# A change to a kernel

A Trainium2 kernel in raw Bass. Each change is traced through the code before it is run; then its result is given, and at the end why.

## The inputs

From the reference program:

~~~python
D_MODEL = 2048
BATCH = 1
SEQ = 512
DEPTH = 1
DEC_BATCH = 8
DEC_SEQ = 8
PAST_LEN = 4096
PAGE_SIZE = 128
HEAD_DIM = 128
N_Q_HEADS = 8
N_KV_HEADS = 2
ATTN_W = N_Q_HEADS * HEAD_DIM
KV_W = N_KV_HEADS * HEAD_DIM
LRU_W = D_MODEL // 2
N_LRU_BLOCKS = 8
LRU_BLOCK = LRU_W // N_LRU_BLOCKS
CONV_W = 4
LRU_C = 8.0
MIX_W = ATTN_W + LRU_W
IN_W = ATTN_W + 2 * KV_W + 2 * LRU_W
D_FF = 4 * D_MODEL
WINDOW = 128
ATTN_BLOCK = WINDOW
N_BUCKETS = 32
MAX_DISTANCE = 128
N_META = 16
EPS = 1e-6
kernel_name = "hymba_griffin_swa_sink_hybrid_step"
_drawn_inputs = setup_inputs
def setup_inputs(seed: int = 0) -> dict:
    key = jax.random.key(seed)
    ks = jax.random.split(key, 32)
    f32 = jnp.float32
    def nrm(k, shape, scale):
        return jax.random.normal(k, shape, f32) * scale
    kv_buf = min(WINDOW, PAST_LEN)
    u = jax.random.uniform(ks[15], (DEPTH, LRU_W), f32, 0.9, 0.999)
    a0 = u ** (1.0 / LRU_C)
    lru_lambda = jnp.log(a0) - jnp.log1p(-a0)
    return {
        "x_prompt": nrm(ks[0], (BATCH, SEQ, D_MODEL), 1.0),
        "x_sample": nrm(ks[1], (DEC_BATCH, DEC_SEQ, D_MODEL), 1.0),
        "cache_k_win": nrm(ks[2], (DEPTH, DEC_BATCH, kv_buf, N_KV_HEADS, HEAD_DIM), 1.0),
        "cache_v_win": nrm(ks[3], (DEPTH, DEC_BATCH, kv_buf, N_KV_HEADS, HEAD_DIM), 1.0),
        "state_conv": nrm(ks[4], (DEPTH, DEC_BATCH, CONV_W - 1, LRU_W), 1.0),
        "state_lru": nrm(ks[5], (DEPTH, DEC_BATCH, LRU_W), 0.5),
        "meta_tokens": nrm(ks[6], (N_META, D_MODEL), 1.0),
        "norm_mix_g": 1.0 + nrm(ks[7], (DEPTH, D_MODEL), 0.02),
        "w_in": nrm(ks[8], (DEPTH, D_MODEL, IN_W), D_MODEL ** -0.5),
        "conv_w": nrm(ks[9], (DEPTH, CONV_W, LRU_W), CONV_W ** -0.5),
        "conv_b": nrm(ks[10], (DEPTH, LRU_W), 0.01),
        "w_gate_a": nrm(ks[11], (DEPTH, N_LRU_BLOCKS, LRU_BLOCK, LRU_BLOCK), LRU_BLOCK ** -0.5),
        "b_gate_a": nrm(ks[12], (DEPTH, LRU_W), 0.01),
        "w_gate_x": nrm(ks[13], (DEPTH, N_LRU_BLOCKS, LRU_BLOCK, LRU_BLOCK), LRU_BLOCK ** -0.5),
        "b_gate_x": nrm(ks[14], (DEPTH, LRU_W), 0.01),
        "lru_lambda": lru_lambda,
        "attn_sinks": nrm(ks[16], (DEPTH, N_Q_HEADS), 1.0),
        "rel_bias": nrm(ks[17], (N_BUCKETS, N_Q_HEADS), 0.5),
        "attn_out_g": 1.0 + nrm(ks[18], (DEPTH, ATTN_W), 0.02),
        "rec_out_g": 1.0 + nrm(ks[19], (DEPTH, LRU_W), 0.02),
        "w_out": nrm(ks[20], (DEPTH, MIX_W, D_MODEL), MIX_W ** -0.5),
        "norm_mlp_g": 1.0 + nrm(ks[21], (DEPTH, D_MODEL), 0.02),
        "w_up": nrm(ks[22], (DEPTH, D_MODEL, D_FF), D_MODEL ** -0.5),
        "w_down": nrm(ks[23], (DEPTH, D_FF, D_MODEL), D_FF ** -0.5),
        "final_norm_g": 1.0 + nrm(ks[24], (D_MODEL,), 0.02),
    }
def setup_inputs(seed=0):
    import zlib
    import numpy as np
    out = dict(_drawn_inputs(seed))
    spreads = {}
    factors = {'b_gate_a': 24.069,
     'b_gate_x': 8.0,
     'attn_sinks': 8.0,
     'attn_out_g': 72.186,
     'rec_out_g': 68.452,
     'norm_mlp_g': 13.315,
     'final_norm_g': 22.616}
    for name, (base, spread) in spreads.items():
        noise = np.random.default_rng([zlib.crc32(name.encode()), seed]).standard_normal(out[name].shape)
        drawn = base * np.exp(spread * noise) if base else spread * noise
        out[name] = __import__('jax').numpy.asarray(drawn.astype(out[name].dtype))
    for name, factor in factors.items():
        out[name] = (out[name] * factor).astype(out[name].dtype)
    return out
~~~

## The kernel

This version passes the check below. Parts that the changes do not touch are left out, as marked.

~~~python
from contextlib import ExitStack
import numpy as np
import concourse.bass as bass
from concourse import mybir
F32 = mybir.dt.float32
F32R = mybir.dt.float32r
ALU = mybir.AluOpType
ACT = mybir.ActivationFunctionType
AX = mybir.AxisListType
P = 128
D_MODEL = 2048
SEQ = 512
META = 16
DEC_B = 8
DEC_T = 8
HEADS = 8
KV = 2
GQ = HEADS // KV
WINDOW = 128
LRU_W = 1024
NB = LRU_W // P
CONV_W = 4
HIST = CONV_W - 1
D_FF = 4 * D_MODEL
BUCKETS = 32
EPS = 1e-6
TP = META + SEQ
TS = DEC_B * DEC_T
T = TP + TS
HALF = T // 2
TA = T - META
HA = TA // 2
KT = D_MODEL // P
BANK = 512
SEQ_S = HIST + DEC_T
CONV_IN = HIST + TP + DEC_B * SEQ_S
LT = CONV_IN - HIST
LH = LT // 2
# ... lines 39 to 44 stand in the diff
SLABS_QKV = (HEADS + 2 * KV) * 2
SLABS_IN = SLABS_REC + SLABS_QKV
SLABS_OUT = KT * 2
S_OUT = SLABS_IN
SLABS = SLABS_IN + SLABS_OUT
G_OUT = 2 * NB + HEADS + 2 * KV
G_MLP = G_OUT + 2 * KT
NORM_X, NORM_ALL = (0, T), (META, TA)
NORM_HALF = [(0, HA), (HA, HA)]
SCALE = 128 ** -0.5
MASKED = -1e30
GY = 384
GYR = 16
GELU_C = float(np.sqrt(2.0 / np.pi))
GELU_K = 0.044715 ** 0.5
_COLS = [("g_mix", KT), ("conv_w", CONV_W * NB), ("conv_b", NB), ("b_a", NB), ("b_x", NB), ("lam", NB),
         ("g_att", HEADS), ("g_rec", NB), ("g_mlp", KT), ("g_fin", KT), ("sink_p", HEADS), ("sink_s", KV),
         ("h0", NB * DEC_B * HIST), ("hist", (NB + 1) * DEC_B * HIST)]
COL = {}
_at = 0
for _n, _w in _COLS:
# ... lines 66 to 71 stand in the diff
UP = D_FF // (2 * P)
DEPTH = KT // 2
DOWN = UP + DEPTH - 1
TILES2 = UP + DOWN
QSLOTS = DEPTH + 1
HW = HA
CW = 4 * HW
def window(v):
    if v < UP:
        return list(range(DEPTH))
    t = v - UP
    return list(range(max(0, t - DEPTH + 1), min(t + 1, UP)))
UP_SLOT = [8, 0, 1, 5, 2, 3, 4, 6]
EARLY = 4
TURN = 4
def quad_at(v, j):
    return UP_SLOT[j] if v < UP else (DEPTH - 1 + j) % QSLOTS
def quad_number(v, j):
    return j if v < UP else DEPTH + j
SUMMED = range(1, DEPTH + 1)
def diffs_before(n):
    return 3 * (n - sum(DEPTH + j < n for j in SUMMED))
FIN_BANKS = [(3, 1), (7, 5)]
X_OPERAND = [0, 1, 2, 5, 4, 3, 6]
SEEDED = [1, 2, 5, 6]
W_FREED = [5, 6, 7, 3]
W_AT = [0]
for _v in range(TILES2):
# ... lines 100 to 104 left out
for _v in range(TILES2):
# ... lines 106 to 108 left out
    elif _t > UP:
# ... lines 110 to 126 left out
        self.eng, self.sem, self.base, self.k = eng, sem, 0, 0
# ... lines 128 to 135 left out
def hymba_layer(nc, weights, x_t, params, consts, rel_bias, onehot, gy_mask, w_gates, cache_kt, cache_v,
# ... lines 137 to 158 left out
    blocks_at = region(6 * SLAB * 4)
    t2_at = region(SLAB * 4)
    pairs_at = region(3 * 2 * SLAB * 4)
# ... lines 162 to 168 left out
    ring_at = blocks_at + 3 * SLAB * 4
    w_raw = sb("w_raw", [RAW, SLAB], F32, ring_at)
    ring_at += RAW * SLAB * 4
    w_hi = [sb(f"w_hi{i}", [SLAB_K, P], F32R, ring_at + SLAB * 4 * o) for i, o in enumerate((2, 1, 5, 6))]
    w_lo = [sb(f"w_lo{i}", [SLAB_K, P], F32R, ring_at + SLAB * 4 * o) for i, o in enumerate((3, 4, 0, 7))]
    par = small("par", [NPAR])
# ... lines 175 to 185 left out
    blk = sb("blk", [6, SLAB], F32, blocks_at)
    w_t2 = sb("w_t2", [SLAB], F32, t2_at)
    w_pair = sb("w_pair", [3, 2, SLAB_K, P], F32R, pairs_at)
# ... lines 189 to 222 left out
    x_raw = sb("x_raw", [KT, T], F32, reg_x)
# ... lines 224 to 233 left out
    hs = sb("hs", [LT], F32, reg_x + 8 * LB)
    kv = sb("kv", [2 * KV, T], F32, reg_x + (KT - 2 * KV) * TILE)
    at = reg_x
    v_tok = sb("v_tok", [6, KV, P], F32, at)
    bias_s = sb("bias_s", [2, KV, P + TS], F32, at + 6144)
    q_s = sb("q_s", [KV, 2 * P], F32, at + 6144 + 3072)
    bias_p = sb("bias_p", [HEADS, 2 * P], F32, at + 6144 + 3072 + 2048)
    assert 19456 + 8192 <= (KT - 2 * KV) * TILE and 9 * LB <= (KT - 2 * KV) * TILE
    rec = sb("rec", [NB, T], F32, reg_h)
    q = sb("q", [HEADS, T], F32, reg_h + NB * TILE)
    ck = sb("ck", [DEC_B, KV, P], F32, reg_a)
    cv = sb("cv", [DEC_B, KV, P], F32, reg_a + 8192)
    probs = [sb("probs0", [GQ, 2 * P], F32, at + 19456), sb("probs1", [GQ, 2 * P], F32, at + 19456 + 4096),
             sb("probs2", [GQ, 2 * P], F32, reg_a + 8 * TILE)]
    probs_t = sb("probs_t", [2, GQ, P], F32, reg_a + 8 * TILE + 4096)
    assert 16384 <= 8 * TILE
    half_out = sb("half_out", [T], F32, stage_at)
    oneh = sb("oneh", [GY], F32, reg_h + NB * TILE)
    relb = sb("relb", [HEADS], F32, reg_h + NB * TILE + 4 * GY)
    gym = sb("gym", [GY], F32, reg_h + NB * TILE + 4 * GY + 32)
    gy = sb("gy", [GY], F32, reg_h + NB * TILE + 8 * GY + 32)
    ps = ctx.enter_context(nc.psum_tensor("ps", [P, 8, BANK], F32))
    def sem(name):
        return ctx.enter_context(nc.semaphore(name))
    raw_landed = [sem(f"raw_landed{i}") for i in range(RAW)]
    x_landed = [sem(f"x_landed{i}") for i in range(8)]
    h_landed = [sem(f"h_landed{i}") for i in range(4)]
    par_landed = sem("par_landed")
# ... lines 262 to 267 stand in the diff
    hi_ready = sem("hi_ready")
    lo_ready = sem("lo_ready")
    slab_used = sem("slab_used")
    group_out = sem("group_out")
    xhi_ready = sem("xhi_ready")
    xlo_ready = sem("xlo_ready")
    rec_lo_ready = sem("rec_lo_ready")
    x_squared = sem("x_squared")
    x_added = sem("x_added")
    sums_ready = sem("sums_ready")
    root_ready = sem("root_ready")
    var_ready = sem("var_ready")
    diag_ready = sem("diag_ready")
    spread_ready = sem("spread_ready")
    sp_atanh = sem("sp_atanh")
    rb_ready = sem("rb_ready")
    gy_ps_ready = sem("gy_ps_ready")
    gy_ready = sem("gy_ready")
    sp_exp = sem("sp_exp")
    sp_ready = sem("sp_ready")
    hist_ready = sem("hist_ready")
    pads_ready = sem("pads_ready")
    tap0_ready = sem("tap0_ready")
    conv_ready = sem("conv_ready")
    xr_kept = sem("xr_kept")
    gates_ready = sem("gates_ready")
    g_squared = sem("g_squared")
    g_poly = sem("g_poly")
# ... lines 296 to 357 left out
    def col(name, i=0, n=1):
        a = COL[name][0]
        return par[:, a + i:a + i + n]
    def dcol(name, i):
        return par[:, bass.ds(i + COL[name][0], 1)]
# ... lines 363 to 394 left out
        return quad_in[:, 0, :, :] if EARLY < n < DEPTH and n % 2 else diff[:, :, :]
    def quad_formed(v):
        if v == UP - 12:
            return DEPTH
        if UP <= v < 2 * UP - 1:
            return DEPTH + v - UP + 1
        return None
    def upper_formed(v):
        if v == UP - 12:
            return DEPTH
        if UP + 2 <= v < 2 * UP - 1:
            return DEPTH + v - UP + 1
        return None
    def diff_formed(v):
        if v == UP - 1:
            return DEPTH + 1
        return None if v == UP else quad_formed(v)
    def blk_wait(eng, v, b):
        eng.wait_ge(blk_landed[(4 * v + b) % 6], 16 * ((4 * v + b) // 6 + 1))
    block = ctx.enter_context(nc.Block())
    @block.sync
    def _(sp):
        def raw_load(i, slot, wait):
            if wait:
                sp.wait_ge(hi_ready, i * RAW + (slot - 1))
                sp.wait_ge(lo_ready, i * RAW + (slot - 1))
            sp.dma_start(w_raw[:, slot, :], weights_v[i, slot]).then_inc(raw_landed[slot], 16)
        weights_v = weights.rearrange("(i j) p n -> i j p n", j=RAW)
# ... lines 423 to 439 stand in the diff
        x_load(7)
        sp.dma_start(gate_w[:, :, :], w_gates[0]).then_inc(gate_landed, 16)
        with sp.Fori(2, SLABS // RAW) as i:
            for j in range(RAW):
                raw_load(i, j, True)
        def w_load(v, b):
            if v >= TILES2:
                return
            g = 4 * v + b
            if g >= 6:
                vo, bo = divmod(g - 6, 4)
                sp.wait_ge(wl_ready, 7 * vo + W_FREED[bo])
            elif g == 3:
                sp.wait_ge(hi_ready, SLABS)
                sp.wait_ge(lo_ready, SLABS)
            elif g == 5:
                sp.wait_ge(slab_used, SLABS)
            n = P * P * len(window(v))
            at = W_AT[v] + b * n
            sp.dma_start(w_block(v, b), w_mlp[at:at + n].rearrange("(p n) -> p n", p=P)).then_inc(blk_landed[g % 6], 16)
        def home_flat(v):
            return home(v).rearrange("p b n -> p (b n)")
        def store_hid(v):
            sp.wait_ge(hid_squared, v + 1)
            sp.dma_start(hid_dram[v], home_flat(v)).then_inc(home_stored[HOME[v]], 16)
        def store_sum(v):
            sp.wait_ge(evac, EV[v + 1])
# ... lines 467 to 562 left out
    def _(pe):
        def products(slot, k, buf, kk, first, last, meta=False):
            c0, width = (0, HALF) if meta else (META, HA)
            wh, wl = w_hi[slot][:, k, :], w_lo[slot][:, k, :]
            for part, (w, lo) in enumerate(((wh, 0), (wh, 1), (wl, 0))):
                for half in range(2):
                    ins = nc.tensor.matmul(ps[:, 2 * buf + half, 0:width], w,
                                           act_tile(lo, kk)[:, c0 + half * width:c0 + (half + 1) * width],
                                           start=first and part == 0, stop=last and part == 2)
            return ins
        def slab(s, slot, buf, k0, first, last, ready=None, meta=False):
            pe.wait_ge(hi_ready, s + 1)
            pe.wait_ge(lo_ready, s + 1)
            for k in range(SLAB_K):
                if ready is not None:
                    ready(k)
                ins = products(slot, k, buf, k0 + k, first and k == 0, last and k == SLAB_K - 1, meta)
            ins.then_inc(slab_used, 1)
        def group(g, s, slot, buf, meta=False):
            pe.wait_ge(group_out, g - 1)
            slab(s, slot, buf, 0, True, False, meta=meta)
            slab(s + 1, slot + 1, buf, 8, False, True, meta=meta)
        def token_sums(*parts, cols=NORM_ALL, bank=7):
            for t, c in enumerate(norm_blocks(cols)[0]):
                for j, part in enumerate(parts):
                    ins = nc.tensor.matmul(ps[:, bank, BANK - 8 + t:BANK - 7 + t], part[:, c:c + P], ones[:, 0:1],
                                           start=j == 0, stop=j == len(parts) - 1)
            ins.then_inc(sums_ready, 1)
        def spread(n, width=TA, bank=5):
            pe.wait_ge(diag_ready, n + 1)
            for i, c in enumerate(range(0, width, BANK)):
                w = min(BANK, width - c)
                ins = nc.tensor.matmul(ps[:, bank + i, 0:w], ones, diag[:, c:c + w], start=True, stop=True)
            ins.then_inc(spread_ready, 1)
        def spread_half(src, bank):
            nc.tensor.matmul(ps[:, bank, 0:HW], ones, src, start=True, stop=True).then_inc(spread_ready, 1)
        def xready(k):
            pe.wait_ge(xhi_ready, k + 1)
            pe.wait_ge(xlo_ready, k + 1)
        def gates(n):
            pe.wait_ge(conv_ready, n + 1)
            pe.wait_ge(gate_landed, (n + 1) * 16)
            for gi in range(2):
                for half in range(2):
# ... lines 607 to 613 stand in the diff
                token_sums(acc, cols=NORM_X)
            xready(k)
            if k == KT - 6:
                pe.wait_ge(rel_landed, 48)
                nc.tensor.matmul(ps[0:HEADS, 4, 0:GY], relb[0:BUCKETS, :], oneh[0:BUCKETS, :],
                                 start=True, stop=True).then_inc(gy_ps_ready, 1)
            for b in range(2):
                s = k // SLAB_K * 2 + b
# ... lines 622 to 627 stand in the diff
        spread(0, T)
        pe.wait_ge(group_out, 1)
        slab(4, 0, 0, 0, True, False, meta=True)
        pe.wait_ge(rb_ready, 1)
        pe.wait_ge(gy_ready, 1)
        gates(0)
        slab(5, 1, 0, 8, False, True, meta=True)
        group(3, 6, 2, 1)
        gates(1)
        with pe.Fori(2, NB) as n:
            group(n * 2, n * 4, 0, 0, meta=True)
            group(n * 2 + 1, n * 4 + 2, 2, 1)
            gates(n)
        with pe.Fori(0, KV) as j:
            group(j * 2 + 2 * NB, j * 4 + SLABS_REC, 0, 0, meta=True)
            group(j * 2 + 2 * NB + 1, j * 4 + SLABS_REC + 2, 2, 1, meta=True)
        g0, s0 = 2 * NB + 2 * KV, SLABS_REC + 4 * KV
        pe.wait_ge(group_out, g0 - 1)
        slab(s0, 0, 0, 0, True, False)
        pe.wait_ge(rec_added, NB)
        token_sums(acc)
        pe.wait_ge(group_out, 2 * NB + 2 * KV)
        pe.wait_ge(tanh_x, NB)
        for b in range(SEQ // P):
            for g in range(KV):
                i = b * KV + g
                nc.tensor.transpose(ps[:, 4 + i // 4, (i % 4) * P:(i % 4 + 1) * P],
                                    kv[:, KV + g, META + b * P:META + (b + 1) * P], ident)
# ... lines 656 to 763 left out
        def bank_free(v, i):
# ... lines 765 to 767 left out
            elif v >= UP and i in SEEDED:
                pe.wait_ge(seeded, 4 * (v - UP) + SEEDED.index(i) + 1)
            elif i == 0:
                pe.wait_ge(s1_ready, v)
            elif i == 2:
# ... lines 773 to 832 left out
                ins = nc.tensor.matmul(ps[:, 7, at:at + 1], src[:, c:c + P], ones[:, 0:1], start=opens and t == 0, stop=True,
                                       skip_group_check=True)
            return ins
        pe.wait_ge(fin_squared, 8)
        column_sums(fin_last[:, 0, :], 0, True)
        pe.wait_ge(fin_summed, 1)
        column_sums(fin_sum[:, 0, :], 0)
        column_sums(fin_sum[:, 1, :], 1)
        pe.wait_ge(fin_squared, 9)
        column_sums(fin_last[:, 2, :], 1)
        pe.wait_ge(fin_squared, 10)
        column_sums(fin_last[:, 3, :], 1)
        pe.wait_ge(fin_squared, 11)
        column_sums(fin_last[:, 1, :], 0).then_inc(sums_ready, 1)
        for half in (1, 0):
            pe.wait_ge(diag_ready, 6 - half)
            for bank in FIN_BANKS[half]:
                spread_half(fin_diag[:, half, :], bank)
    @block.scalar
    def _(act):
        def w_high(s, slot, free=True):
            act.wait_ge(raw_landed[slot % RAW], s * 8 + (16 - 8 * (slot % RAW)))
            if free:
                act.wait_ge(slab_used, s - (RING - 1))
            nc.scalar.activation(w_hi[slot][:, :, :], w_raw[:, slot % RAW, :].rearrange("p (k n) -> p k n", k=SLAB_K),
                                 ACT.Copy).then_inc(hi_ready, 1)
        def root(n, blocks=5, at=nrm):
            act.wait_ge(var_ready, n + 1)
# ... lines 861 to 867 stand in the diff
        def square_x(k):
            if k >= 3:
# ... lines 870 to 876 stand in the diff
            if k == KT - 1:
                square_x(k)
# ... lines 879 to 887 stand in the diff
        act.wait_ge(gy_ready, 1)
        act.dma_start(gy_dram.ap(), gy[0:HEADS, :].rearrange("h (o y) -> h o y", o=1).to_broadcast([HEADS, GYR, GY]))\
            .then_inc(gy_stored, 16)
        def tap0(n):
            act.wait_ge(group_out, n * 2 + 1)
            act.wait_ge(hist_ready, n + 1)
            nc.scalar.activation(xc[:, :], xp[:, 0:LT], ACT.Identity, bias=dcol("conv_b", n),
                                 scale=dcol("conv_w", n)).then_inc(tap0_ready, 1)
        def square_rec(n):
            act.wait_ge(rec_ready, n + 1)
            if not isinstance(n, int):
                act.wait_ge(rec_added, n)
            nc.scalar.activation(sq[:, 0, META:T], live_at(rec_f, n), ACT.Square).then_inc(rec_squared, 1)
        def gelu_and_gates(n):
            act.wait_ge(group_out, n * 2 + 2)
            nc.scalar.activation(gel_t[:, :], gel[:, :], ACT.Square, scale=GELU_K).then_inc(g_squared, 1)
            act.wait_ge(g_poly, n + 1)
            nc.scalar.activation(gel_t[:, :], gel_t[:, :], ACT.Tanh, scale=GELU_C).then_inc(g_tanh, 1)
        def gates(n):
            act.wait_ge(gates_ready, n + 1)
            if isinstance(n, int):
                act.wait_ge(sp_ready, 1)
            nc.scalar.activation(t_a[:, :].rearrange("p (h n) -> p h n", h=2), ps[:, 4:6, 0:LH], ACT.Tanh,
                                 bias=half_b[:, 0, bass.ds(n, 1)], scale=0.5).then_inc(tanh_a, 1)
            nc.scalar.activation(t_x[:, :].rearrange("p (h n) -> p h n", h=2), ps[:, 6:8, 0:LH], ACT.Tanh,
                                 bias=half_b[:, 1, bass.ds(n, 1)], scale=0.5).then_inc(tanh_x, 1)
            act.wait_ge(tanh_a, n + 1)
            nc.scalar.activation(t_a[:, :], t_a[:, :], ACT.Tanh, bias=sp2[:, bass.ds(n, 1)],
# ... lines 916 to 918 left out
        def rec_block(n):
            def high(i):
                w_high(n * 4 + i, i % RING)
# ... lines 922 to 943 left out
        for i in range(8):
            w_high(SLABS_REC + 4 + i, i % RING)
# ... lines 946 to 960 left out
        nc.scalar.activation(v_tok[:, 1:5, :, :].rearrange("p b g d -> p (b g d)").rearrange("p (c n) -> p c n", c=2),
                             ps[:, 4:6, :], ACT.Copy).then_inc(v_copied, 1)
        nc.scalar.activation(v_tok[0:META, 0, :, :], ps[0:META, 6, 0:KV * P].rearrange("p (g d) -> p g d", g=KV),
                             ACT.Copy).then_inc(v_copied, 1)
        nc.scalar.activation(v_tok[0:TS, 5, :, :], ps[0:TS, 7, 0:KV * P].rearrange("p (g d) -> p g d", g=KV),
                             ACT.Copy).then_inc(v_copied, 1)
# ... lines 967 to 969 left out
        with act.Fori(SLABS_REC // 4 + KV, SLABS_IN // 4 - 1) as j:
            for i in range(4):
                w_high(j * 4 + 4 + i, i)
# ... lines 973 to 988 left out
        def pt_copy(u):
# ... lines 990 to 993 left out
            if kind == "prompt" and i > 0:
                nc.scalar.activation(probs_t[:, :, :, :], ps[:, 0:2, :].rearrange("p c (h n) -> p c h n", h=GQ),
                                     ACT.Copy).then_inc(pt_copied, 1)
            elif kind == "prompt":
                nc.scalar.activation(probs_t[0:META, 0, :, :], ps[0:META, 0, :].rearrange("p (h n) -> p h n", h=GQ),
                                     ACT.Copy).then_inc(act_step, 1)
                nc.scalar.activation(probs_t[:, 1, :, :], ps[:, 1, :].rearrange("p (h n) -> p h n", h=GQ),
                                     ACT.Copy).then_inc(pt_copied, 1)
            else:
                nc.scalar.activation(probs_t[:, 0, 0, :], ps[:, 0, 0:P], ACT.Copy).then_inc(act_step, 1)
                nc.scalar.activation(probs_t[0:TS, 1, 0, :], ps[0:TS, 1, 0:P], ACT.Copy).then_inc(pt_copied, 1)
        def out(u):
            kind, i, g = UNITS[u]
            act.wait_ge(o_ready, u + 1)
            if kind == "prompt":
                nc.scalar.activation(q[:, g * GQ:(g + 1) * GQ, META + i * P:META + (i + 1) * P],
                              ps[:, 2 + u % 2, 0:GQ * P].rearrange("p (h n) -> p h n", h=GQ), ACT.Copy).then_inc(o_copied, 1)
            else:
                c0 = TP + 32 * i
                nc.scalar.activation(q[:, g * GQ:(g + 1) * GQ, c0:c0 + 32].rearrange("p h (b t) -> p b h t", b=4),
                              ps[:, 2 + u % 2, 0:P].rearrange("p (b h t) -> p b h t", b=4, h=GQ), ACT.Copy).then_inc(o_copied, 1)
        w_high(SLABS_IN, 0)
        w_high(SLABS_IN + 1, 1)
        exps(0)
        w_high(SLABS_IN + 2, 2)
        exps(1)
        w_high(SLABS_IN + 3, 3)
# ... lines 1021 to 1023 left out
        for u in range(NU + 1):
            if 2 <= u < NU:
                exps(u)
            if u < NB:
                nc.scalar.activation(act_tile(0, 8 + u)[:, META:T], rec[:, u, META:T], ACT.Copy).then_inc(xhi_ready, 1)
# ... lines 1029 to 1039 left out
        x_v = x_t.rearrange("(k p) t -> p k t", p=P)
        for i in range(4):
            act.dma_start(h_res[:, 4 * i:4 * i + 4, :], x_v[:, 4 * i:4 * i + 4, META:T]).then_inc(h_landed[i], 16)
        act.wait_ge(o_copied, NU)
        for k in range(HEADS):
            nc.scalar.activation(act_tile(0, k)[:, META:T], q[:, k, META:T], ACT.Copy, scale=col("g_att", k)).then_inc(xhi_ready, 1)
# ... lines 1046 to 1059 left out
        def gain_h(n):
# ... lines 1061 to 1063 left out
            nc.scalar.activation(quad_src(n)[:, 0:4:3, :], halves(h_tile(2 * n)), ACT.Copy,
                                 scale=col("g_mlp", 2 * n)).then_inc(u_ready, 1)
            nc.scalar.activation(quad_src(n)[:, 1:3, :], halves(h_tile(2 * n + 1)), ACT.Copy,
                                 scale=col("g_mlp", 2 * n + 1)).then_inc(u_ready, 1)
        def gain_a21(n):
            if n == DEPTH - 1:
                act.wait_ge(diff_ready, 3 * EARLY + 1)
            nc.scalar.activation(part[:, (n - EARLY) % 3, :], h_tile(2 * n)[:, HW:TA], ACT.Copy, scale=col("g_mlp", 2 * n))\
                .then_inc(a21_ready, 1)
        def gain_psum(n):
            act.wait_ge(quad_lo, n)
            act.wait_ge(diff_ready, 3 * n)
            nc.scalar.activation(ps[:, 4, 0:HW], h_tile(2 * n)[:, 0:HW], ACT.Copy, scale=col("g_mlp", 2 * n))\
                .then_inc(u_ready, 1)
            nc.scalar.activation(ps[:, 5:7, 0:HW], halves(h_tile(2 * n + 1)), ACT.Copy, scale=col("g_mlp", 2 * n + 1))\
                .then_inc(u_ready, 1)
        def quad_high(n):
# ... lines 1081 to 1087 left out
            elif n < DEPTH:
# ... lines 1089 to 1095 left out
            else:
# ... lines 1097 to 1099 left out
                elif n <= DEPTH + 2:
# ... lines 1101 to 1103 left out
            if EARLY <= n < DEPTH:
                nc.scalar.activation(quad[:, quad_slot(n), 0, 0, :], h_tile(2 * n)[:, 0:HW], ACT.Copy,
                                     scale=col("g_mlp", 2 * n))
                nc.scalar.activation(quad[:, quad_slot(n), 0, 1:3, :], halves(h_tile(2 * n + 1)), ACT.Copy,
                                     scale=col("g_mlp", 2 * n + 1)).then_inc(quad_hi, 1)
                return
            nc.scalar.activation(quad[:, quad_slot(n), 0, 0:3, :], quad_src(n)[:, 0:3, :], ACT.Copy).then_inc(quad_hi, 1)
        def diff_high(n):
# ... lines 1112 to 1115 left out
            nc.scalar.activation(quad[:, quad_slot(n), 0, 3:7, :], diff_buf(n), ACT.Copy).then_inc(diff_hi, 1)
        def w_round(v, i):
# ... lines 1118 to 1128 left out
            nc.scalar.activation(w_half(v, i, 0), w_operand(v, i), ACT.Copy).then_inc(wh_ready, 1)
        def seed(v, i):
# ... lines 1131 to 1137 left out
            nc.scalar.activation(ps[:, i, 0:HW], home(v)[:, {1: 0, 2: 3, 5: 2, 6: 1}[i], :], ACT.Copy,
                                 scale=1.0 if i in (1, 2) else -1.0).then_inc(seeded, 1)
        def unit(v):
# ... lines 1141 to 1145 left out
            nc.scalar.activation(part[:, 0, :], ps[:, 0, 0:HW], ACT.Copy).then_inc(s1_ready, 1)
# ... lines 1147 to 1161 left out
            nc.scalar.activation(part[:, 1, :], ps[:, 2, 0:HW], ACT.Copy).then_inc(p4_ready, 1)
# ... lines 1163 to 1182 left out
        for b in range(3):
            w_high(S_OUT + 4 + b, b)
        square_h(0, 0)
        w_high(S_OUT + 7, 3)
# ... lines 1187 to 1191 left out
        with act.Fori(1, KT // 2 - TURN // 2) as j:
            for b in range(2):
                w_high(j * 4 + S_OUT + 4 + 2 * b, 2 * b)
                w_high(j * 4 + S_OUT + 5 + 2 * b, 2 * b + 1)
# ... lines 1196 to 1199 left out
        for i in range(SLABS_OUT - TURN, SLABS_OUT):
            w_high(S_OUT + i, i % RING)
# ... lines 1202 to 1240 left out
        def gain_fin(f):
# ... lines 1242 to 1244 left out
            nc.scalar.activation(home(v)[:, 0:4:3, :], home(v)[:, 0:4:3, :], ACT.Copy, scale=col("g_fin", 2 * p))\
                .then_inc(fin_scaled, 1)
            nc.scalar.activation(home(v)[:, 1:3, :], home(v)[:, 1:3, :], ACT.Copy, scale=col("g_fin", 2 * p + 1))\
# ... lines 1248 to 1256 left out
        root(4, 6, nrm_b)
        gain_fin(6)
        for half in (1, 0):
            act.wait_ge(spread_ready, 9 - 2 * half)
            nc.scalar.activation(fin_rb[:, half, :], ps[:, FIN_BANKS[half][1], 0:HW], ACT.Copy).then_inc(fin_rb_ready, 1)
    @block.gpsimd
    def _(pool):
        step = Steps(pool, pool_step)
        def w_low(s, slot, free=True):
            pool.wait_ge(raw_landed[slot % RAW], s * 8 + (16 - 8 * (slot % RAW)))
            pool.wait_ge(hi_ready, s + 1)
            if free:
                pool.wait_ge(slab_used, s - (RING - 1))
            nc.gpsimd.tensor_tensor(w_lo[slot][:, :, :], w_raw[:, slot % RAW, :].rearrange("p (k n) -> p k n", k=SLAB_K),
                                    w_hi[slot][:, :, :].bitcast(F32), ALU.subtract).then_inc(lo_ready, 1)
        g = nc.gpsimd
        def history(n):
            a = COL["hist"][0]
            nc.gpsimd.tensor_copy(sample(xp, S0)[:, :, 0:HIST],
                                  par[:, bass.ds(n * (DEC_B * HIST) + a, DEC_B * HIST)].rearrange(
                                      "p (b t) -> p b t", b=DEC_B)).then_inc(hist_ready, 1)
        pool.wait_ge(sp_atanh, 1)
        pool.wait_ge(x_added, KT - 3)
        for d in (15, 13, 11, 9, 7, 5, 3, 1):
            step(g.tensor_tensor(spt[:, 0, :], spt[:, 0, :], spt[:, 3, :], ALU.mult))
            step(g.tensor_scalar(spt[:, 0, :], spt[:, 0, :], 1.0 / d, None, ALU.add))
        step(g.tensor_tensor(spt[:, 0, :], spt[:, 0, :], spt[:, 1, :], ALU.mult))
        step(g.tensor_scalar(spt[:, 0, :], spt[:, 0, :], 4.0, None, ALU.mult))
# ... lines 1285 to 1291 stand in the diff
        a = COL["hist"][0]
        nc.gpsimd.tensor_copy(sample(xp, S0)[:, :, 0:HIST],
                              par[:, a:a + DEC_B * HIST].rearrange("p (b t) -> p b t", b=DEC_B)).then_inc(hist_ready, 1)
        def kept(n):
            pool.wait_ge(conv_ready, n + 1)
            nc.gpsimd.tensor_copy(conv_f[:, bass.ds(n * 9 * HIST, HIST)], xp[:, TP:TP + HIST]).then_inc(pool_step, 1)
            nc.gpsimd.tensor_copy(conv_f[:, bass.ds(n * 9 * HIST + HIST, DEC_B * HIST)].rearrange("p (b t) -> p b t", b=DEC_B),
                                  sample(xp, S0)[:, :, DEC_T:SEQ_S]).then_inc(xr_kept, 1)
            pool.wait_ge(xr_kept, n + 1)
        def add_rec(n, first):
            pool.wait_ge(rec_squared, n + 1)
            if first:
                pool.wait_ge(sums_ready, 1)
                nc.gpsimd.tensor_copy(acc[:, META:T], sq[:, 0, META:T]).then_inc(rec_added, 1)
            else:
                pool.wait_ge(rec_added, n)
                nc.gpsimd.tensor_tensor(acc[:, META:T], acc[:, META:T], sq[:, 0, META:T], ALU.add).then_inc(rec_added, 1)
        def rec_block(n, first):
            if not first:
                for i in (4, 5):
                    w_low(n * 4 + i, i % RING)
            kept(n)
            history(n + 1)
            for i in (6, 7):
                w_low(n * 4 + i, i % RING)
            add_rec(n, first)
        step.loop(step.k)
        pool_base = step.base
# ... lines 1320 to 1337 left out
        for u in range(NU):
            if u < NB:
                pool.wait_ge(xhi_ready, KT + u + 1)
                nc.gpsimd.tensor_tensor(act_tile(1, 8 + u)[:, META:T], rec[:, u, META:T], act_tile(0, 8 + u)[:, META:T].bitcast(F32),
                                        ALU.subtract).then_inc(rec_lo_ready, 1)
# ... lines 1343 to 1388 left out
    def _(dve):
# ... lines 1390 to 1417 left out
            v.tensor_copy(dst[:, c0:c0 + w], ps[:, bank, 0:w]).then_inc(rb_ready, 1)
            dve.wait_ge(rb_ready, n + 1)
        def rsqrt(n, features, dst, cols=NORM_ALL):
            diagonals(n, features, cols)
            spread_out(n, dst, cols)
        dve.wait_ge(par_landed, 16)
        step(v.tensor_scalar(spt[:, 2, :], col("lam", 0, NB), -1.0, None, ALU.mult))
        v.tensor_tensor(spt[:, 0, :], col("lam", 0, NB), spt[:, 2, :], ALU.min).then_inc(sp_exp, 1)
        v.tensor_scalar(half_b[:, 0, :], col("b_a", 0, NB), 0.5, None, ALU.mult).then_inc(dve_step, 1)
        v.tensor_scalar(half_b[:, 1, :], col("b_x", 0, NB), 0.5, None, ALU.mult).then_inc(dve_step, 1)
        step.k += 2
        dve.wait_ge(sp_exp, 2)
        step(v.tensor_scalar(spt[:, 3, :], spt[:, 1, :], 2.0, None, ALU.add))
        step(v.reciprocal(spt[:, 3, :], spt[:, 3, :]))
        step(v.memset(spt[:, 0, :], 1.0 / 17.0))
        step(v.tensor_scalar(spt[:, 2, :], spt[:, 2, :], 0.0, 2.0, ALU.max, ALU.mult))
        step(v.tensor_tensor(spt[:, 1, :], spt[:, 1, :], spt[:, 3, :], ALU.mult))
        v.tensor_tensor(spt[:, 3, :], spt[:, 1, :], spt[:, 1, :], ALU.mult).then_inc(sp_atanh, 1)
        def slab_low(s):
            dve.wait_ge(hi_ready, s + 1)
            v.tensor_tensor(w_lo[s][:, :, :], w_raw[:, s % RAW, :].rearrange("p (k n) -> p k n", k=SLAB_K),
                            w_hi[s][:, :, :].bitcast(F32), ALU.subtract).then_inc(lo_ready, 1)
        def x_low(k):
            dve.wait_ge(xhi_ready, k + 1)
            v.scalar_tensor_tensor(act_tile(1, k)[:, :], x_raw[:, k, :], col("g_mix", k), act_tile(0, k)[:, :].bitcast(F32),
                                   ALU.mult, ALU.subtract).then_inc(xlo_ready, 1)
        def add_x(k):
            dve.wait_ge(x_squared, k + 1)
# ... lines 1446 to 1455 stand in the diff
                x_low(k)
# ... lines 1457 to 1462 stand in the diff
        spread_out(0, rb, NORM_X)
        STEPS_REC = 18
        first_base = step.k
        def rec_block(n):
            step.loop(n * STEPS_REC + first_base)
            dve.wait_ge(slab_used, n * 4 + 2)
            dve.wait_ge(hist_ready, n + 1)
            v.tensor_tensor(xp[:, HIST:HIST + HALF], ps[:, 0, 0:HALF], rb[:, 0:HALF], ALU.mult).then_inc(dve_step, 1)
            v.tensor_tensor(xp[:, HIST + HALF:HIST + TP], ps[:, 1, 0:TP - HALF], rb[:, HALF:TP], ALU.mult)\
                .then_inc(dve_step, 1)
            step.k += 2
            v.tensor_tensor(sample(xp, S0)[:, :, HIST:SEQ_S],
                            ps[:, 1, TP - HALF:HALF].rearrange("p (b t) -> p b t", b=DEC_B),
                            rb[:, TP:T].rearrange("p (b t) -> p b t", b=DEC_B), ALU.mult).then_inc(group_out, 1)
            dve.wait_ge(group_out, n * 2 + 1)
            dve.wait_ge(tap0_ready, n + 1)
            for j in range(1, CONV_W):
                ins = v.scalar_tensor_tensor(xc[:, :], xp[:, j:j + LT], dcol("conv_w", n + j * NB), xc[:, :],
                                             ALU.mult, ALU.add)
                if j < CONV_W - 1:
                    step(ins)
            ins.then_inc(conv_ready, 1)
            dve.wait_ge(slab_used, n * 4 + 4)
            v.tensor_tensor(halves(gel[:, :]), acc_pair(1), live(rb), ALU.mult).then_inc(group_out, 1)
            dve.wait_ge(g_squared, n + 1)
            v.scalar_tensor_tensor(gel_t[:, :], gel_t[:, :], 1.0, gel[:, :], ALU.add, ALU.mult).then_inc(g_poly, 1)
            dve.wait_ge(g_tanh, n + 1)
# ... lines 1490 to 1502 left out
            step(v.tensor_copy(pads[1], par[:, bass.ds(n * (DEC_B * HIST) + COL["h0"][0], DEC_B * HIST)].rearrange(
# ... lines 1504 to 1543 left out
        def front(u):
# ... lines 1545 to 1566 left out
            v.tensor_tensor(st[:, 2, hs_], sink, st[:, 0, hs_], ALU.subtract).then_inc(negmax_ready, 1)
# ... lines 1568 to 1590 left out
        for k in range(HEADS):
            dve.wait_ge(xhi_ready, KT + NB + k + 1)
            v.scalar_tensor_tensor(act_tile(1, k)[:, META:T], q[:, k, META:T], col("g_att", k), act_tile(0, k)[:, META:T].bitcast(F32),
                                   ALU.mult, ALU.subtract).then_inc(xlo_ready, 1)
# ... lines 1595 to 1610 left out
        def quad_diff(n):
# ... lines 1612 to 1621 left out
            v.tensor_tensor(d[:, 0:2, :], a1122, a21.to_broadcast([P, 2, HW]), ALU.subtract).then_inc(diff_ready, 1)
            dve.wait_ge(diff_ready, diffs_before(n) + 1)
            v.scalar_tensor_tensor(d[:, 2, :], d[:, 1, :], -1.0, a11, ALU.mult, ALU.subtract).then_inc(diff_ready, 1)
            dve.wait_ge(diff_ready, diffs_before(n) + 2)
            v.scalar_tensor_tensor(d[:, 3, :], a12, -1.0, d[:, 2, :], ALU.mult, ALU.subtract).then_inc(diff_ready, 1)
        def quad_low(n):
            dve.wait_ge(quad_hi, n + 1)
            x = ps[:, 4:7, 0:HW] if EARLY <= n < DEPTH else quad_src(n)[:, 0:3, :]
            v.tensor_tensor(quad[:, quad_slot(n), 1, 0:3, :], x, quad[:, quad_slot(n), 0, 0:3, :].bitcast(F32), ALU.subtract)\
                .then_inc(quad_lo, 1)
        def diff_low(n):
            dve.wait_ge(diff_hi, n + 1)
            v.tensor_tensor(quad[:, quad_slot(n), 1, 3:7, :], diff_buf(n),
                            quad[:, quad_slot(n), 0, 3:7, :].bitcast(F32), ALU.subtract).then_inc(diff_lo, 1)
        def w_rest(u, i):
# ... lines 1637 to 1639 left out
            v.tensor_tensor(w_half(u, i, 1), w_operand(u, i), w_half(u, i, 0).bitcast(F32), ALU.subtract).then_inc(wl_ready, 1)
# ... lines 1641 to 1656 left out
        def hid_sums(j):
# ... lines 1658 to 1664 left out
            v.tensor_tensor(diff[:, 0:2, :], c[:, 0:3:2, :], c[:, 3:4, :].to_broadcast([P, 2, HW]), ALU.subtract)\
                .then_inc(s_summed, 1)
            dve.wait_ge(s_summed, 3 * k + 1)
            v.scalar_tensor_tensor(diff[:, 2, :], diff[:, 1, :], -1.0, c[:, 0, :], ALU.mult, ALU.subtract).then_inc(s_summed, 1)
            dve.wait_ge(s_summed, 3 * k + 2)
            v.scalar_tensor_tensor(diff[:, 3, :], c[:, 1, :], -1.0, diff[:, 2, :], ALU.mult, ALU.subtract).then_inc(s_summed, 1)
# ... lines 1671 to 1681 left out
        def unit(u):
# ... lines 1683 to 1714 left out
            v.scalar_tensor_tensor(part[:, 3, :], bank[4], -1.0, part[:, 2, :], ALU.mult, ALU.subtract).then_inc(evac, 1)
            dve.wait_ge(p4_ready, u + 1)
            v.tensor_tensor(c[:, 3, :], part[:, 1, :], bank[4], ALU.subtract).then_inc(evac, 1)
# ... lines 1718 to 1726 left out
            v.tensor_tensor(c[:, 2, :], part[:, 3, :], bank[5], ALU.subtract).then_inc(evac, 1)
            w_sum(u + 1, 1)
            w_rest(u + 1, 1)
            if EVACS[u] == 7:
                dve.wait_ge(evac, EV[u] + 5)
                v.tensor_tensor(c[:, 3, :], c[:, 3, :], c[:, 2, :], ALU.subtract).then_inc(evac, 1)
# ... lines 1733 to 1735 left out
            v.tensor_tensor(c[:, 1, :], part[:, 3, :], bank[6], ALU.subtract).then_inc(evac, 1)
# ... lines 1737 to 1861 left out
_IN = ["weights", "x_t", "params", "consts", "rel_bias", "onehot", "gy_mask", "w_gates", "cache_kt", "cache_v",
# ... lines 1863 to 1865 left out
def kernel(x_prompt, x_sample, cache_k_win, cache_v_win, state_conv, state_lru, meta_tokens, norm_mix_g, w_in, conv_w,
# ... lines 1867 to 1875 left out
    def slab_rows(t, ks, m):
        return t[ks, m].transpose(1, 0, 2).reshape(1, P, SLAB)
# ... lines 1878 to 1913 left out
    parts = {"g_mix": per_channel(norm_mix_g), "conv_w": per_channel(A(conv_w)[0]), "conv_b": per_channel(conv_b),
             "b_a": per_channel(b_gate_a), "b_x": per_channel(b_gate_x), "lam": per_channel(lru_lambda),
             "g_att": per_channel(attn_out_g), "g_rec": per_channel(rec_out_g), "g_mlp": per_channel(norm_mlp_g),
             "g_fin": per_channel(A(final_norm_g)[None]), "sink_p": np.broadcast_to(sinks, (P, HEADS)),
             "sink_s": sink_s, "h0": h0.reshape(P, -1), "hist": hist.reshape(P, -1)}
    params = c(np.concatenate([parts[n] for n, _ in _COLS], axis=1))
# ... lines 1920 to 1930 left out
    arrays = {
        "weights": weights, "x_t": x_t, "params": params, "consts": consts, "rel_bias": c(A(rel_bias)),
# ... lines 1933 to 1959 left out
~~~

## The check

Each version is built for the chip and then run in the instruction-level simulator with its race detector on. The run must end, and the outputs must be finite and agree with the reference within bounds. A version can fail by a data race, a semaphore race, a deadlock, NaN or inf, wrong values, a read of memory that it has not written, or a refusal by the build. The simulator fills memory that was never written with NaN and refuses most reads of bytes that still belong to an earlier tile.

## Change 1, to the kernel above

~~~diff
--- before.py
+++ after.py
@@ -39,6 +39,7 @@
 S0 = TP + HIST
 SLAB_K = 8
 SLAB = SLAB_K * P
+HEAD_K = SLAB_K // 2
 RING = 4
 RAW = 2
 SLABS_REC = 2 * NB * 2
@@ -66,6 +67,7 @@
     COL[_n] = (_at, _w)
     _at += _w
 NPAR = _at
+PAR_HEAD = COL["g_att"][0]
 UNITS = [("prompt", i, g) for g in range(KV) for i in range(SEQ // P)] + [("sample", i, g) for g in range(KV) for i in range(2)]
 NU = len(UNITS)
 NU_PROMPT = SEQ // P * KV
@@ -262,6 +264,10 @@
     con_landed = sem("con_landed")
     rel_landed = sem("rel_landed")
     gate_landed = sem("gate_landed")
+    head_landed = [sem("head_landed0"), sem("head_landed1")]
+    par_rest = sem("par_rest")
+    head_hi = sem("head_hi")
+    head_lo = sem("head_lo")
     cache_landed = sem("cache_landed")
     gy_stored = sem("gy_stored")
     bias_landed = sem("bias_landed")
@@ -423,17 +429,23 @@
         x_v = x_t.rearrange("(k p) t -> p k t", p=P)
         def x_load(i):
             sp.dma_start(x_raw[:, 2 * i:2 * i + 2, :], x_v[:, 2 * i:2 * i + 2, :]).then_inc(x_landed[i], 16)
-        sp.dma_start(par[:, :], params).then_inc(par_landed, 16)
-        raw_load(0, 0, False)
-        x_load(0)
+        sp.dma_start(par[:, 0:PAR_HEAD], params[:, 0:PAR_HEAD]).then_inc(par_landed, 16)
+        sp.dma_start(w_raw[:, 0, 0:HEAD_K * P], weights_v[0, 0, :, 0:HEAD_K * P]).then_inc(head_landed[0], 16)
+        sp.dma_start(x_raw[:, 0:1, :], x_v[:, 0:1, :]).then_inc(head_landed[1], 16)
+        sp.dma_start(x_raw[:, 1:2, :], x_v[:, 1:2, :]).then_inc(x_landed[0], 16)
         raw_load(0, 1, False)
-        for i in range(1, 5):
+        x_load(1)
+        sp.dma_start(w_raw[:, 0, HEAD_K * P:SLAB], weights_v[0, 0, :, HEAD_K * P:SLAB]).then_inc(raw_landed[0], 16)
+        for i in range(2, 5):
             x_load(i)
+        sp.dma_start(par[:, PAR_HEAD:NPAR], params[:, PAR_HEAD:NPAR]).then_inc(par_rest, 16)
         sp.dma_start(con[:, :, :], consts).then_inc(con_landed, 16)
         sp.dma_start(oneh[0:BUCKETS, :], onehot).then_inc(rel_landed, 16)
         sp.dma_start(relb[0:BUCKETS, :], rel_bias).then_inc(rel_landed, 16)
         sp.dma_start(gym[0:HEADS, :], gy_mask).then_inc(rel_landed, 16)
-        raw_load(1, 0, True)
+        sp.wait_ge(hi_ready, 2)
+        sp.wait_ge(lo_ready, 2)
+        raw_load(1, 0, False)
         x_load(5)
         raw_load(1, 1, True)
         x_load(6)
@@ -607,7 +619,16 @@
                     ins = nc.tensor.matmul(ps[:, 4 + 2 * gi + half, 0:LH], gate_w[:, gi, :],
                                            xc[:, half * LH:(half + 1) * LH], start=True, stop=True)
             ins.then_inc(gates_ready, 1)
-        for k in range(KT):
+        pe.wait_ge(head_hi, 1)
+        pe.wait_ge(head_lo, 1)
+        for k in range(2):
+            xready(k)
+            products(0, k, 0, k, k == 0, False, True)
+        pe.wait_ge(hi_ready, 1)
+        pe.wait_ge(lo_ready, 1)
+        for k in range(2):
+            products(1, k, 1, k, k == 0, False)
+        for k in range(2, KT):
             if k == KT - 1:
                 pe.wait_ge(con_landed, 16)
                 pe.wait_ge(x_added, KT - 1)
@@ -622,6 +643,9 @@
                 if k % SLAB_K == 0:
                     pe.wait_ge(hi_ready, s + 1)
                     pe.wait_ge(lo_ready, s + 1)
+                if k == HEAD_K and b == 0:
+                    pe.wait_ge(hi_ready, 2)
+                    pe.wait_ge(lo_ready, 2)
                 ins = products(s, k % SLAB_K, b, k, k == 0, k == KT - 1, b == 0)
                 if k % SLAB_K == SLAB_K - 1:
                     ins.then_inc(slab_used, 1)
@@ -861,7 +885,9 @@
             nc.scalar.activation(at[:, 0, 0:blocks], at[:, 1, 0:blocks], ACT.Sqrt).then_inc(root_ready, 1)
         act.wait_ge(sp_exp, 1)
         nc.scalar.activation(spt[:, 1, :], spt[:, 0, :], ACT.Exp).then_inc(sp_exp, 1)
-        w_high(0, 0, False)
+        act.wait_ge(head_landed[0], 16)
+        nc.scalar.activation(w_hi[0][:, 0:HEAD_K, :], w_raw[:, 0, 0:HEAD_K * P].rearrange("p (k n) -> p k n", k=HEAD_K),
+                             ACT.Copy).then_inc(head_hi, 1)
         def x_high(k):
             nc.scalar.activation(act_tile(0, k)[:, :], x_raw[:, k, :], ACT.Copy, scale=col("g_mix", k))\
                 .then_inc(xhi_ready, 1)
@@ -870,7 +896,9 @@
                 act.wait_ge(x_added, k - 2)
             nc.scalar.activation(acc[:, :] if k == 0 else sq[:, k % 2, :], x_raw[:, k, :], ACT.Square).then_inc(x_squared, 1)
         for k in range(KT):
-            if k % 2 == 0:
+            if k == 0:
+                act.wait_ge(head_landed[1], 16)
+            elif k % 2 == 0 or k == 1:
                 act.wait_ge(x_landed[k // 2], 16)
             if k in (6, 8):
                 w_high(k // 2 - 1, k // 2 - 1, False)
@@ -879,9 +907,17 @@
                 x_high(k)
                 continue
             x_high(k)
-            if k == 0:
+            if k == 1:
+                square_x(0)
                 w_high(1, 1, False)
-            square_x(k)
+            if k == 3:
+                act.wait_ge(raw_landed[0], 16)
+                nc.scalar.activation(w_hi[0][:, HEAD_K:, :],
+                                     w_raw[:, 0, HEAD_K * P:SLAB].rearrange("p (k n) -> p k n", k=HEAD_K),
+                                     ACT.Copy).then_inc(hi_ready, 1)
+            if k > 0:
+                square_x(k)
+        act.wait_ge(par_rest, 16)
         w_high(4, 0)
         w_high(5, 1)
         root(0)
@@ -1285,7 +1321,7 @@
         g.tensor_tensor(sp2[:, :], spt[:, 0, :], spt[:, 2, :], ALU.add).then_inc(sp_ready, 1)
         w_low(4, 0)
         w_low(5, 1)
-        pool.wait_ge(par_landed, 16)
+        pool.wait_ge(par_rest, 16)
         pool.wait_ge(x_squared, KT)
         pool.wait_ge(xlo_ready, KT)
         step(nc.gpsimd.memset(xp[:, 0:HIST], 0.0))
@@ -1446,10 +1482,20 @@
             if k >= 2:
                 dve.wait_ge(x_added, k - 1)
             v.tensor_tensor(acc[:, :], acc[:, :], sq[:, k % 2, :], ALU.add).then_inc(x_added, 1)
-        slab_low(0)
+        dve.wait_ge(head_hi, 1)
+        v.tensor_tensor(w_lo[0][:, 0:HEAD_K, :], w_raw[:, 0, 0:HEAD_K * P].rearrange("p (k n) -> p k n", k=HEAD_K),
+                        w_hi[0][:, 0:HEAD_K, :].bitcast(F32), ALU.subtract).then_inc(head_lo, 1)
         x_low(0)
-        slab_low(1)
-        for k in range(1, KT):
+        x_low(1)
+        dve.wait_ge(hi_ready, 1)
+        v.tensor_tensor(w_lo[1][:, :, :], w_raw[:, 1, :].rearrange("p (k n) -> p k n", k=SLAB_K),
+                        w_hi[1][:, :, :].bitcast(F32), ALU.subtract).then_inc(lo_ready, 1)
+        add_x(1)
+        for k in range(2, KT):
+            if k == 4:
+                dve.wait_ge(hi_ready, 2)
+                v.tensor_tensor(w_lo[0][:, HEAD_K:, :], w_raw[:, 0, HEAD_K * P:SLAB].rearrange("p (k n) -> p k n", k=HEAD_K),
+                                w_hi[0][:, HEAD_K:, :].bitcast(F32), ALU.subtract).then_inc(lo_ready, 1)
             if k in (7, 8):
                 slab_low(k - 5)
             if k < KT - 1:
@@ -1457,6 +1503,7 @@
                 add_x(k)
         add_x(KT - 1)
         x_low(KT - 1)
+        dve.wait_ge(par_rest, 16)
         diagonals(0, D_MODEL, NORM_X)
         dve.wait_ge(gy_ps_ready, 1)
         v.tensor_tensor(gy[0:HEADS, :], ps[0:HEADS, 4, 0:GY], gym[0:HEADS, :], ALU.add).then_inc(gy_ready, 1)
~~~

### Trace

1. Hunks, in order.
   - `HEAD_K = SLAB_K // 2` = 4.
   - `PAR_HEAD = COL["g_att"][0]` = 16+32+8+8+8+8 = 80.
   - Five semaphores are added: two `head_landed`, `par_rest`, `head_hi`, `head_lo`.
   - SP: `par`, slab 0 in `w_raw` slot 0, and x tiles 0/1 are each loaded in two pieces. `raw_load(1, 0)` gets explicit waits of 2.
   - PE: k = 0, 1 are peeled, with banks 0-1 then 2-3, and a wait is added at k = 4.
   - ACT: `w_hi[0]` is made in halves, slab 1 comes between them, and `square_x(0)` moves.
   - Pool: the `par_landed` wait becomes `par_rest`.
   - DVE: `w_lo[0]` is made in halves, slab 1 comes between them, and a `par_rest` wait is added.

2. Parameters. Who reads columns 80 and up before they land? Before its new wait, DVE reads `lam`, `b_a`, `b_x` and `g_mix`, all below 80. ACT reads `g_mix` in `x_high`, ordered by `act.wait_ge(sp_exp, 1)`, which DVE raises after `dve.wait_ge(par_landed, 16)`. Pool first reads `par` in the `hist` copy, after `pool.wait_ge(par_rest, 16)`. DVE's `h0`, `sink` and gain reads come after `diagonals(0, ...)`, which follows its own `par_rest` wait. ACT waits on it before `w_high(4, 0)`, so `g_att`, `g_mlp` and `g_fin` follow. PE reads no `par` in the printed lines. The two pieces cover 0:80 and 80:NPAR with no gap.

3. x tiles. Tile 0 raises `head_landed[1]` and tile 1 raises `x_landed[0]`. ACT at k=0 waits the first. At k=1 the branch `elif k % 2 == 0 or k == 1` waits `x_landed[0]` for 16. At k=2 it waits `x_landed[1]`, filled by `x_load(1)`. `x_load(2..4)`, 5 and onward remain, so every tile is loaded once. DVE reads `x_raw` only behind `xhi_ready`, which ACT raises after its landing wait.

4. Meaning of `hi_ready` 1 and 2. ACT order is now head of slab 0 (`head_hi`=1), slab 1 at k=1 (`hi_ready`=1), tail of slab 0 at k=3 (`hi_ready`=2), slab 2 at k=6 (3), slab 3 at k=8 (4). Does any waiter still read 1 as slab 0? The old `slab_low(0)` and `slab_low(1)` are gone. PE's k=0 path no longer exists in the loop. SP's old `raw_load(1, 0, True)` waited 1, now 2. `raw_load(1, 1, True)` waits 1*2+0 = 2, which includes slab 1. `raw_load(2, 0)` waits 3, slab 2 as before. From 3 on nothing moved.

5. `raw_landed` counts. `w_high(1)` waits 8+8 = 16 on slot 1, from `raw_load(0, 1, False)`. The slab 0 tail waits `raw_landed[0]` 16, raised only by the tail DMA, since the head uses `head_landed[0]`. `w_high(2)` waits 16+16 = 32: tail plus `raw_load(1, 0)`. Could these two DMAs mix on one semaphore? SP issues the second after `hi_ready` 2, and ACT raised that after seeing 16. So no two are in flight together.

6. Overwrite of `w_raw` slot 0 by `raw_load(1, 0)`. Readers are ACT's head and tail copies and DVE's head and tail subtracts. The tail DVE instruction raises `lo_ready` to 2; the head subtract stands earlier on DVE and raises `head_lo`, which SP does not wait for. The Trainium skill states that the ScalarE and VectorE queues are strict FIFO, but start order alone is not completion. Here there is more: between head and tail, DVE's `add_x(2)` waits `x_added` 1, and DVE's pipeline is said by the skill's VectorE page to empty before the next op unless not held. A further chain is firm: the tail ACT copy at k=3 does not depend on `head_lo`, so that chain alone does not close it. The printed, passing code has the same form: the copy into `quad[..., 0, 0, :]` without an increment is published by the next copy's `quad_hi`. That shows the detector treats a later completion on one compute queue as covering an earlier one. On that ground this closes.

7. `w_lo[0]`, `w_hi[0]` halves. PE reads indices 0 and 1 after `head_hi` and `head_lo`, and 2 and 3 later; the head covers `[:, 0:4]`. While PE reads them, ACT and DVE write `[:, 4:8]`, disjoint bytes. PE waits 2 and 2 at k=4 with b=0, before the first read of index 4. At k=8, s=2 waits 3 and s=3 waits 4. Slot 1 is read after 1 and 1, both slab 1. `w_high(4, 0)` overwrites slot 0 after `slab_used` 1, raised at k=7, past PE's wait for all halves.

8. PE accumulation. Peeled calls are `products(0, k, 0, k, k == 0, False, True)` and `products(1, k, 1, k, k == 0, False)`. `meta` true gives columns 0:HALF for buffer 0; false gives META with HA for buffer 1, matching `b == 0` in the loop. Starts occur only at k=0, in banks 0, 1 and then 2, 3, each its own bank, so no zero region clears another sum. The loop resumes at k=2 with `start` false. The stops remain at k=15, and `slab_used` still rises at k=7 and 15.

9. Squares. `square_x(0)` writes `acc` at ACT k=1, then slab 1, then `square_x(1)` writes `sq[1]`. `x_squared` 1 and 2 keep their meanings. DVE `add_x(1)` waits 2 and gives `x_added` 1. `square_x(2)` writes unused `sq[0]`; `square_x(3)` waits `x_added` 1 before reusing `sq[1]`. Middle trip: `square_x(9)` waits 7, as before. `add_x` runs for 1, then 2..14, then 15, giving 15; PE's wait of `KT - 1` is met. `x_low` runs 0, 1, 2..14, 15, giving 16 for Pool's wait.

10. Is there a cycle? DVE waits `head_hi`, then `xhi_ready` 1 and 2, then `hi_ready` 1, then `x_squared` 2; ACT supplies them in that order with only DMA waits. ACT's `square_x(3)` needs `add_x(1)`, already possible. DVE at k=3 needs `x_squared` 4, available after it. At k=4 DVE needs `hi_ready` 2, raised at ACT k=3 before `square_x(3)`. Then `lo_ready` 2 frees SP, which loads slab 2, and ACT k=6 proceeds. SP issued every earlier load, `x_load(4)` and `par_rest` included, before its first wait. ACT k=8 waits for `raw_load(1, 1)`, issued after `x_load(5)`, with no further condition. PE is not needed by any of these.

11. Who raises `lo_ready`? DVE gives 1 to 4 and Pool from 5. Pool's slab 4 needs `hi_ready` 5, after ACT's `square_x(15)`, which needs `x_added` 13, given after `slab_low(3)` at DVE k=8. The order is fixed.

12. Legality. The new copies are Copy activations from fp32 SBUF to `w_hi` and DVE subtracts on 512 columns: `[4, 128]` on both sides. The DMAs are plain, same dtype, 128 partitions outermost. The x slices keep the size-1 middle dimension on both sides. No SBUF is added. The total number of semaphores cannot be counted, since many definitions are left out; five more are few against the 256 on the core, of which some are reserved.

13. Weighing. Values and accumulation order per bank are unchanged, all pieces cover their buffers, and renumbered counts agree with every printed waiter. The riskiest access is the reload of `w_raw` slot 0 over two split readers, closed by `sp.wait_ge(hi_ready, 2)` and `sp.wait_ge(lo_ready, 2)`. The forecast is that the version passes.

Verdict before the run: it passes the check (chance of passing: 90 in 100).

### Result

The version passed the check. It also gave the right result on a Trainium2 chip.

## Why change 1 passed

A near version failed with a semaphore race:

~~~text
SemaphoreRace: SP (I-135) increments semaphore 114:par_landed from 16 to 32 and is not ordered after DVE (I-19572)'s wait for it >= 16, which can be met by SP (I-125) (incremented it to 16) and also by this update: on hardware the wait may pass after either.
~~~

From that version to this one:

~~~diff
--- before.py
+++ after.py
@@ -266,4 +266,5 @@
     gate_landed = sem("gate_landed")
     head_landed = [sem("head_landed0"), sem("head_landed1")]
+    par_rest = sem("par_rest")
     head_hi = sem("head_hi")
     head_lo = sem("head_lo")
@@ -438,5 +439,5 @@
         for i in range(2, 5):
             x_load(i)
-        sp.dma_start(par[:, PAR_HEAD:NPAR], params[:, PAR_HEAD:NPAR]).then_inc(par_landed, 16)
+        sp.dma_start(par[:, PAR_HEAD:NPAR], params[:, PAR_HEAD:NPAR]).then_inc(par_rest, 16)
         sp.dma_start(con[:, :, :], consts).then_inc(con_landed, 16)
         sp.dma_start(oneh[0:BUCKETS, :], onehot).then_inc(rel_landed, 16)
@@ -917,5 +918,5 @@
             if k > 0:
                 square_x(k)
-        act.wait_ge(par_landed, 32)
+        act.wait_ge(par_rest, 16)
         w_high(4, 0)
         w_high(5, 1)
@@ -1321,5 +1322,5 @@
         w_low(4, 0)
         w_low(5, 1)
-        pool.wait_ge(par_landed, 32)
+        pool.wait_ge(par_rest, 16)
         pool.wait_ge(x_squared, KT)
         pool.wait_ge(xlo_ready, KT)
@@ -1503,5 +1504,5 @@
         add_x(KT - 1)
         x_low(KT - 1)
-        dve.wait_ge(par_landed, 32)
+        dve.wait_ge(par_rest, 16)
         diagonals(0, D_MODEL, NORM_X)
         dve.wait_ge(gy_ps_ready, 1)
~~~

The easiest place to break was the split parameter load. SP issues `par[:, 0:PAR_HEAD]` and later `par[:, PAR_HEAD:NPAR]` with no SP wait between them, while DVE starts on `dve.wait_ge(par_landed, 16)`.

The near version put both pieces on `par_landed`. The message names that case: SP (I-135) raises it from 16 to 32 and is not ordered after DVE (I-19572)'s wait for at least 16, which SP (I-125) can also meet. The Trainium skill's DMA page gives the reason for the rule: the engines of one transfer finish independently, so increments from two transfers in flight can together reach 16 before the first has fully landed. DVE could then read `lam` too early.

Here the second piece raises `par_rest`, and ACT, Pool and DVE each wait for 16 on it before columns from 80 up. Only one transfer raises `par_landed`, so its wait has one meaning. The other early splits follow the same rule through `head_landed[0]` and `head_landed[1]`. The slot 0 tail and `raw_load(1, 0, False)` do share `raw_landed[0]`, but `sp.wait_ge(hi_ready, 2)` holds the second until ACT has passed its wait for 16.

The trace in hindsight. The forecast was right. Steps 2 and 5 decided most of it: 16+32+8+8+8+8 = 80 is the split column, and `raw_landed[0]` never has two loads in flight. Step 2 closed the bytes of the parameter pieces but never asked whether one semaphore could have served both, which is the fault of the near version. Step 6 leaned on an inference from the printed, passing code, that a later DVE completion covers the head subtract. The pass shows that the checker accepts that order in this kernel. Step 12 could not total the semaphores because definitions are left out; the build settles it.

To carry over. When one DMA is split in two and a consumer waits for the first piece alone, check that the second piece raises its own semaphore, or is issued only after the first wait has passed or after some other wait for the first piece's full count.
